# A change to a kernel

A Trainium2 kernel in raw Bass. Each change is traced through the code before it is run; then its result is given, and at the end why.

## The inputs

From the reference program:

~~~python
D_MODEL = 1024
BATCH = 1
SEQ = 512
DEPTH = 2
RW_HEADS = 8
RW_HEAD_DIM = 64
RW_WIDTH = RW_HEADS * RW_HEAD_DIM
RW_DECAY_RANK = 64
RW_ICLR_RANK = 64
RW_GATE_RANK = 128
RW_COLS = 3 * RW_WIDTH + RW_DECAY_RANK + RW_ICLR_RANK + RW_GATE_RANK
RW_GN_EPS = 64e-5
RET_HEADS = 4
RET_QK_DIM = 64
RET_V_DIM = 128
RET_QK_WIDTH = RET_HEADS * RET_QK_DIM
RET_V_WIDTH = RET_HEADS * RET_V_DIM
RET_COLS = 2 * RET_QK_WIDTH + 2 * RET_V_WIDTH
RET_CHUNK = 128
ROPE_BASE = 10000.0
SG_GROUPS = 4
SG_CHUNK = 128
SG_WIDTH = 512
SG_GROUP_DIM = SG_WIDTH // SG_GROUPS
SG_COLS = 2 * SG_WIDTH
N_BRANCH = 3
BRANCH_WIDTH = 512
GATE_COLS = N_BRANCH * D_MODEL
IN_COLS = RW_COLS + RET_COLS + SG_COLS + GATE_COLS
D_FF = 2816
CONV_WIDTH = 3
EPS = 1e-6
DEPTH_2 = 1
MEM_LEN = 256
HEAD_DIM = 64
CONV_CH = D_MODEL // 4
ATTN_HEADS = (3 * D_MODEL // 4) // HEAD_DIM
ATTN_WIDTH = ATTN_HEADS * HEAD_DIM
MIX_WIDTH = CONV_CH + ATTN_WIDTH
IN_WIDTH = 2 * CONV_CH + 3 * ATTN_WIDTH
MEM_HEADS = 4
def setup_inputs(seed=0):
    out = dict(first_inputs(seed))
    for name, value in second_inputs(seed + 1).items():
        if name != "x":
            out[name + "_2"] = value
    return out
def setup_inputs(seed=0):
    import zlib
    import numpy as np
    out = dict(_drawn_inputs(seed))
    spreads = {}
    factors = {'rw_w_up': 8.0,
     'rw_a0': 2.961,
     'rw_k_k': 3.79,
     'rw_k_a': 2.928,
     'rw_lnx_g': 2.936,
     'sg_ln_g': 3.261,
     'sg_ln_b': 5.347,
     'conv_ln_g_2': 3.464,
     'conv_ln_b_2': 4.935,
     'conv_out_g_2': 4.209,
     'xattn_norm_g_2': 8.0,
     'mem_norm_g_2': 8.0,
     'b_group_2': 26.408,
     'b_router_2': 58.08,
     'final_norm_g_2': 7.918,
     'moe_norm_g_2': 8.0}
    for name, (base, spread) in spreads.items():
        noise = np.random.default_rng([zlib.crc32(name.encode()), seed]).standard_normal(out[name].shape)
        drawn = base * np.exp(spread * noise) if base else spread * noise
        out[name] = __import__('jax').numpy.asarray(drawn.astype(out[name].dtype))
    for name, factor in factors.items():
        out[name] = (out[name] * factor).astype(out[name].dtype)
    return out
~~~

## The kernel

This version passes the check below. Parts that the changes do not touch are left out, as marked.

~~~python
from contextlib import ExitStack
import numpy as np
import concourse.bass as bass
from concourse import mybir
F32 = mybir.dt.float32
F32R = mybir.dt.float32r
ALU = mybir.AluOpType
ACT = mybir.ActivationFunctionType
AX = mybir.AxisListType
P = 128
D = 1024
S = 512
KD = D // P
DEPTH = 2
RW_W = 512
RW_T = 14
PAIRS = RW_W // P
C = 64
NCH = S // C
LEVELS = 5
# ... lines 21 to 64 left out
def flat(ap):
    return ap.rearrange("p a b -> p (a b)")
# ... lines 67 to 70 left out
def next_high(nc, T, act, t):
    act.wait_ge(T.sems["next"]["w_full"][0], 16)
    raw = T.w[:, 0, 0:KD * 256].rearrange("p (k c) -> p k c", k=KD)[:, :, t * P:t * P + P]
    nc.scalar.copy(T.next_hi[:, t, :, :], raw).then_inc(T.sems["next"]["w_hi"], 1)
# ... lines 75 to 87 left out
def sem_set(nc, ctx, prefix, names):
    named, every = {}, []
    for n in names.split():
        n, _, k = n.partition("*")
        made = [ctx.enter_context(nc.semaphore(f"{prefix}_{n}{i if k else ''}")) for i in range(int(k or 1))]
# ... lines 93 to 99 left out
FRONT_CHUNKS = 17
FRONT_SEMS = ("w_full*2 w_hi w_lo done half took*2 clock mean_ready "
# ... lines 102 to 107 left out
class FrontWork:
    def __init__(self, nc, T, homes):
        def at(home, skip, name, *shape, dt=F32):
            return over(nc, home + skip * 1024, "front_" + name, *shape, dt=dt)
        y_sg, y_rw, p, alpha, runs, beta, bonus, spare = homes
# ... lines 113 to 138 left out
def front_phase(nc, T, f, stale, weights, layer, R, homes, y_ret, y_sg):
    p, nxt = R.p, T.sems["next"]
    jobs, half = 2 * FRONT_CHUNKS, KD // 2
    col = lambda name, j: T.lc[:, LCOLS[name][0] + j:LCOLS[name][0] + j + 1]
    B = FrontWork(nc, T, homes)
# ... lines 144 to 148 left out
    with ExitStack() as ctx:
        def part(name, *shape, dt=F32):
            return ctx.enter_context(nc.sbuf_tensor(f"front_{name}_{layer}", [P, *shape], dt))
# ... lines 152 to 170 left out
        def _(sync):
# ... lines 172 to 174 left out
            sync.dma_start(R.masks[:, :, :], T.dram["rmask"]).then_inc(f["masks_loaded"], 16)
            sync.dma_start(B.wsT[:, :], T.dram["sg_wT"][ds(layer, 1)].rearrange("l p c -> p (l c)")).then_inc(
                f["sg_loaded"], 16)
            sync.dma_start(B.causal[:, :], T.dram["causal"]).then_inc(f["sg_loaded"], 16)
            sync.dma_start(B.rows[:, :, :].rearrange("p a b -> p (a b)"),
                           T.dram["sg_rows"][ds(layer, 1), 0:2 * S].to_broadcast([P, 2 * S])).then_inc(
                               f["sg_loaded"], 16)
            for c in range(2, FRONT_CHUNKS):
# ... lines 183 to 189 left out
                if c == 10:
                    sync.wait_ge(f["ret_done"], RET_HEADS)
                    sync.dma_start(B.up[:, :], R.up()[:, 0, :]).then_inc(f["prep_loaded"], 16)
# ... lines 193 to 197 left out
        def _(pool):
            def low(n):
# ... lines 200 to 202 left out
                nc.gpsimd.tensor_tensor(split(w_lo, c, t), raw(c, t), split(w_hi, c, t).bitcast(F32),
                                        ALU.subtract).then_inc(f["w_lo"], 1)
# ... lines 205 to 228 left out
        def _(pe):
            def tokens_job(n):
# ... lines 231 to 238 left out
                for m in range(4):
# ... lines 240 to 249 left out
                    if t == 1 and m == 1:
                        mm.then_inc(f["half"], 1)
# ... lines 252 to 319 left out
            def sum_kk(j):
                if j:
                    pe.wait_ge(f["guarded"], j)
                else:
                    pe.wait_ge(f["decay_ready"], PAIRS)
                    pe.wait_ge(f["rate_ready"], PAIRS)
# ... lines 326 to 355 left out
        def _(act):
            def high(n):
# ... lines 358 to 362 left out
                nc.scalar.copy(split(w_hi, c, t), raw(c, t)).then_inc(f["w_hi"], 1)
            def high_h(ks):
                for k in ks:
                    act.wait_ge(f["h_scaled"], k + 1)
                    nc.scalar.copy(B.early_hi[:, k, :], B.scaled(k)).then_inc(f["early_hi"], 1)
            def keep_high_h(ks):
                act.wait_ge(f["done"], Z_JOBS)
                for k in ks:
                    act.wait_ge(f["early_hi"], k + 1)
                    nc.scalar.copy(T.h_hi[:, k, :], B.early_hi[:, k, :].bitcast(F32)).then_inc(f["copied_hi"], 1)
            def take_tokens(n, b):
                c = n // 2
                dst, x = (vt, 2 * b), c - 2
                if c >= 7:
                    dst, x = (v, 2 * b), c - 7
# ... lines 378 to 445 left out
            def take_rk(j):
# ... lines 447 to 449 left out
                nc.scalar.copy(R.bonus[:, j, :], T.ps[7][:, :]).then_inc(f["rk_taken"], 1)
            rsqrt(act, f["r_rooted"], 0, B.r[:, :], T.ps[6][:, :], 1.0 / D, T.eps(EPS))
            for n in range(jobs):
# ... lines 453 to 455 left out
                if token_chunk(c) and t == 1:
                    act.wait_ge(f["half"], TOKEN_CHUNKS.index(c) + 1)
# ... lines 458 to 490 left out
        def _(dve):
# ... lines 492 to 570 left out
            def betas(j):
                kk, beta = R.alpha[:, j, :], R.beta[:, j, :]
# ... lines 573 to 578 left out
            def bonus(j):
# ... lines 580 to 595 left out
            def low_h():
                for k in range(KD):
                    dve.wait_ge(f["early_hi"], k + 1)
                    nc.vector.tensor_tensor(B.early_lo(k), B.scaled(k), B.early_hi[:, k, :].bitcast(F32),
                                            ALU.subtract).then_inc(f["early_lo"], 1)
# ... lines 601 to 610 left out
            for out, first, count in ((one_less_ka, "k_a", 4), (one_less_mu, "mu", 12)):
                columns = T.lc[:, LCOLS[first][0]:LCOLS[first][0] + count]
# ... lines 613 to 625 left out
            link(nc.vector.memset(R.runs[:, :, :, 0:1], 1.0))
# ... lines 627 to 644 left out
            bonus(0)
            betas(1)
            bonus(1)
            guard(3)
            betas(2)
            bonus(2)
            betas(3)
            bonus(3)
            bias_group(2)
            bias_group(3)
            gate_group(2)
            gate_group(3)
def rwkv_chunk_phases(nc, T, pre, rec, R, home, fetch_first):
    U = 2 * PAIRS
    heads = (slice(0, C), slice(C, 2 * C))
    def sb(kb, name, *shape):
        return over(nc, home + kb * 1024, "rec_" + name, *shape)
    def own_buffers(X, units):
        X.LT, X.X, X.XT, X.T1, X.BT0, X.BT1 = (units(n) for n in "LT X XT T1 BT0 BT1".split())
        X.AkT, X.bT, X.kT, X.vT, X.AbrT, X.AkrT = (units(n) for n in "AkT bT kT vT AbrT AkrT".split())
        X.BT = X.BT0, X.BT1
        return X
    spare = iter(range(12))
    weights = T.w.rearrange("p s c -> p (s c)")
    def in_weights(_):
        i = next(spare)
        return weights[:, i * S:i * S + S].rearrange("p (u c) -> p u c", u=U)
    own = iter((86, 88, 90, 92, 94, 96, 98, 100, 102, 116, 118, 120))
    sets = (own_buffers(Named(), lambda n: sb(next(own), n, U, C)), own_buffers(Named(), in_weights))
    M, Rs, Un = sb(122, "M", PAIRS, C), sb(123, "Rs", PAIRS, C), sb(124, "Un", PAIRS, C)
    rmask = R.masks
    def mask(n):
        return rmask[:, n, :].unsqueeze(1).to_broadcast([P, U, C])
    ident = mask(LEVELS + 4)
    def units(bank):
# ... lines 680 to 685 stand in the diff
        with nc.Block() as block:
            @block.sync
            def _(sync):
                if c == 0:
                    fetch_first(sync)
                    clear(sync, rec["stale"])
                else:
# ... lines 693 to 708 stand in the diff
                    nc.gpsimd.memset(M[:, :, :], 0.0)
# ... lines 710 to 716 stand in the diff
                                                ALU.mult).then_inc(pre[s]["bt_ready"], 1)
# ... lines 718 to 804 stand in the diff
        def of_set(t, s):
            return flat(t[:, 2 * s:2 * s + 2, :])
        with nc.Block() as block:
            @block.sync
            def _(sync):
                for s in range(2):
                    clear(sync, pre[s])
            @block.tensor
            def _(pe):
                for n in range(4):
                    now = chunk_tokens(4 * c + n)
                    def add(kind, lhs, rhs, start, stop, which=(0, 1)):
                        for i in range(2):
                            for s in which:
                                for h in range(2):
                                    q = token_half(s, h) if kind in (RIGHT, SOLVED) else heads[h]
                                    mm = nc.tensor.matmul(region(kind, s)[q, i * C:i * C + C], lhs(s, i, h),
                                                          rhs(s, i, h), start=start and i == 0, stop=stop and i == 1)
                        return mm
                    own = lambda a, b: (lambda s, i, h: (a, b)[s][token_half(s, h), 2 * n + i, :])
                    by_token = lambda t: (lambda s, i, h: t[token_half(s, h), 2 * s + i, :])
                    state = lambda s, i, h: M[heads[h], 2 * s + i, :]
                    features = lambda t: (lambda s, i, h: t[heads[h], 2 * s + i, now])
                    A, B = sets
                    values = own(A.vT, B.vT)
                    add(RIGHT, own(A.AkT, B.AkT), values, True, False).then_inc(rec["part_done"], 1)
                    if n:
                        pe.wait_ge(rec["state_ready"], n)
                    pe.wait_ge(rec["part_done"], 3 * n + 1)
                    add(RIGHT, features(R.alpha), state, False, True).then_inc(rec["right_done"], 1)
                    add(CHANGE, own(A.kT, B.kT), values, True, False)
                    if n:
                        pe.wait_ge(rec["y_taken"], 2 * n)
                    add(Y, values, own(A.AkrT, B.AkrT), True, False).then_inc(rec["part_done"], 1)
                    for s in range(2):
                        pe.wait_ge((rec["right_taken"], rec["right_taken_dve"])[s], n + 1)
                        add(SOLVED, own(A.XT, B.XT), by_token(Rs), True, True, (s,)).then_inc(rec["u_done"], 1)
                    pe.wait_ge(rec["part_done"], 3 * n + 2)
                    add(Y, state, features(R.rho), False, False).then_inc(rec["part_done"], 1)
                    pe.wait_ge(rec["u_taken"], n + 1)
                    pe.wait_ge(rec["u_taken_dve"], n + 1)
                    add(CHANGE, own(A.bT, B.bT), by_token(Un), False, True).then_inc(rec["change_done"], 1)
                    pe.wait_ge(rec["part_done"], 3 * n + 3)
                    add(Y, by_token(Un), own(A.AbrT, B.AbrT), False, True).then_inc(rec["y_done"], 1)
            @block.scalar
            def _(act):
                for n in range(4):
                    act.wait_ge(rec["right_done"], n + 1)
                    nc.scalar.copy(of_set(Rs, 0), region(RIGHT, 0)).then_inc(rec["right_taken"], 1)
# ... lines 854 to 856 left out
                    for s in range(2):
                        nc.scalar.copy(R.y[:, 2 * s:2 * s + 2, chunk_tokens(4 * c + n)],
                                       region(Y, s).rearrange("p (j t) -> p j t", j=2)).then_inc(rec["y_taken"], 1)
            @block.vector
            def _(dve):
                for n in range(4):
# ... lines 863 to 874 left out
                    nc.vector.tensor_tensor(M[:, :, :], M[:, :, :],
                                            R.runs[:, :, 4 * c + n, C:C + 1].to_broadcast([P, PAIRS, C]),
                                            ALU.mult).then_inc(rec["state_ready"], 1)
RWKV_PRE_SEMS = "turned turned_taken t1_done t1_taken lt_ready bt_ready dve products masked x_ready xt_ready step_done"
# ... lines 879 to 883 left out
BACK_ORDER = (1, 2, 0)
# ... lines 885 to 896 left out
def back_fetch(T, sems, layer):
    def fetch(sync, c):
        s, full = c % 2, sems["w_full"][c % 2]
        if c < 12:
            part = pick(T.dram["w_merge"], layer, 4 * BACK_ORDER[c // 4] + c % 4)
            sync.dma_start(T.merge_first[:, :] if c == 0 else T.w[:, s, 0:12 * 256], part).then_inc(full, 16)
        elif c < 16:
            for t in range(2):
                sync.dma_start(T.w[:, s, t * KD * P:(t + 1) * KD * P],
                               pick(T.dram["w_out"], layer, 2 * (c - 12) + t)).then_inc(full, 16)
        elif c < 38:
            sync.dma_start(T.w[:, s, 0:KD * 256], pick(T.dram["ffn_up"], layer, c - 16)).then_inc(full, 16)
        else:
            sync.dma_start(T.w[:, s, 0:FT * P], pick(T.dram["ffn_down"], layer, c - 38)).then_inc(full, 16)
# ... lines 911 to 927 left out
def back_phase(nc, T, f, stale, layer, R, y_ret, y_sg, home, gain):
    B = BackWork(nc, home)
# ... lines 930 to 959 left out
    with nc.Block() as block:
        @block.sync
        def _(sync):
            clear(sync, stale)
            clear(sync, nxt)
            sync.dma_start(B.up[:, :], R.up()[:, 1, :]).then_inc(f["loaded"], 16)
# ... lines 966 to 968 left out
            for c in range(3, BACK_CHUNKS):
                sync.wait_ge(f["w_lo"], BACK_LAST[c - 2] + 1)
                fetch(sync, c)
                if c == 13:
                    sync.wait_ge(f["out_done"], PAIRS)
                    sync.dma_start(B.taps[:, :, :], T.dram["ffn_conv"][ds(layer, 1)].rearrange(
                        "l p j c -> p (l j) c")).then_inc(f["taps_loaded"], 16)
                    sync.dma_start(T.ng2[:, :], pick(T.dram["next_gains"], layer + 1)).then_inc(nxt["gains"], 16)
# ... lines 977 to 984 left out
        def _(pool):
            def low(n):
                pool.wait_ge(f["w_hi"], n + 1)
                nc.gpsimd.tensor_tensor(split(B.w_lo, n), raw(n), split(B.w_hi, n).bitcast(F32),
                                        ALU.subtract).then_inc(f["w_lo"], 1)
# ... lines 990 to 992 left out
        def _(pe):
# ... lines 994 to 1006 left out
            def gate_and_branch(i):
# ... lines 1008 to 1014 left out
                tiles = [[t[:, k, :] for k in range(y_tiles[b].start, y_tiles[b].stop)] for t in (B.y_hi, B.y_lo)]
                passes(2 * i + 1, T.ps[bank + 1][:, :], *tiles, every, True, True).then_inc(f["done"], 1)
# ... lines 1017 to 1025 left out
            def out_gates():
                pe.wait_ge(f["loaded"], 16)
                pe.wait_ge(f["rooted"], PAIRS)
# ... lines 1029 to 1031 left out
            def sum_squares(x, first):
                nc.tensor.matmul(T.ps[6][:, :], T.ones[:, :], x, start=first, stop=not first).then_inc(f["x_summed"], 1)
            def out_tile(m):
                n = OUTS + m
                if m == 0:
                    pe.wait_ge(f["gate_done"], PAIRS)
                    pe.wait_ge(f["out_done"], PAIRS)
# ... lines 1039 to 1120 left out
        def _(act):
            def high(n):
                if n < BACK_JOBS:
                    c = back_chunk(n)
                    act.wait_ge(f["w_full"][c % 2], back_loaded(c))
                    nc.scalar.copy(split(B.w_hi, n), raw(n)).then_inc(f["w_hi"], 1)
            def high_y(tiles):
                for k in range(tiles.start, tiles.stop):
                    nc.scalar.copy(B.y_hi[:, k, :], y[k]).then_inc(f["y_hi"], 1)
# ... lines 1130 to 1141 left out
            def high_m(m):
                act.wait_ge(f["added"], 16 + m + 1)
                nc.scalar.copy(B.m_hi[:, m, :], B.merged[:, m, :]).then_inc(f["m_hi"], 1)
# ... lines 1145 to 1159 left out
            for i in range(24):
# ... lines 1161 to 1173 left out
                if i == 9:
                    act.wait_ge(f["out_done"], PAIRS)
# ... lines 1176 to 1214 left out
        def _(dve):
            link = Chain(dve, f["clock"])
            def low_y(tiles, before):
                for n, k in enumerate(range(tiles.start, tiles.stop)):
                    dve.wait_ge(f["y_hi"], before + n + 1)
                    nc.vector.tensor_tensor(B.y_lo[:, k, :], y[k], B.y_hi[:, k, :].bitcast(F32),
                                            ALU.subtract).then_inc(f["y_lo"], 1)
# ... lines 1222 to 1227 left out
            def finish_out(j):
                yj = y_rw[:, j, :]
                dve.wait_ge(f["rooted"], PAIRS + j + 1)
# ... lines 1231 to 1249 left out
            def low_m(m):
                dve.wait_ge(f["m_hi"], m + 1)
                nc.vector.tensor_tensor(B.m_lo[:, m, :], B.merged[:, m, :], B.m_hi[:, m, :].bitcast(F32),
                                        ALU.subtract).then_inc(f["m_lo"], 1)
# ... lines 1254 to 1256 left out
            def add_square(m, n):
                dve.wait_ge(f["x_squared"], n + 1)
                square = B.next_sq if n > m else B.x_sq
                first = square[:, 0, :] if m == 1 else B.sq_sum
                if m > 1:
                    dve.wait_ge(f["sq_added"], m - 1 + (KD - 2) * (n > m))
                nc.vector.tensor_tensor(B.sq_sum, first, square[:, m % 2, :], ALU.add).then_inc(f["sq_added"], 1)
            def convolve(j):
# ... lines 1265 to 1281 left out
                product, hi, lo = B.conv[:, 2 * s, :], B.made_hi[:, j, :], B.made_lo[:, j, :]
                link(nc.vector.tensor_tensor(product, product, B.conv[:, 2 * s + 1, :], ALU.mult))
                link(nc.vector.tensor_copy(hi, product))
                nc.vector.tensor_tensor(lo, product, hi.bitcast(F32), ALU.subtract).then_inc(f["made"], 1)
# ... lines 1286 to 1300 left out
            for m in range(KD):
# ... lines 1302 to 1304 left out
                nc.vector.scalar_tensor_tensor(out=h_lo[:, m, :], in0=xT[:, m, :], scalar=gain[:, m:m + 1],
                                               in1=h_hi[:, m, :].bitcast(F32), op0=ALU.mult,
                                               op1=ALU.subtract).then_inc(f["u_lo"], 1)
# ... lines 1308 to 1317 left out
            for m in range(KD):
# ... lines 1319 to 1321 left out
                nc.vector.scalar_tensor_tensor(out=h_lo[:, m, :], in0=xT[:, m, :], scalar=T.ng[:, m:m + 1],
                                               in1=h_hi[:, m, :].bitcast(F32), op0=ALU.mult,
                                               op1=ALU.subtract).then_inc(f["z_lo"], 1)
                if 1 <= m <= KD - 2:
                    add_square(m, KD + m)
def swap_halves(sync, out, x, sem):
    for first in range(0, P, 32):
        other = first ^ 32
        sync.dma_start(out[first:first + 32], x[other:other + 32]).then_inc(sem, 16)
# ... lines 1331 to 1337 left out
def over(nc, home, name, *shape, dt=F32):
    return nc.alloc_sbuf_tensor_at(f"{name}_{nc.next_id()}", [P, *shape], dt, offset=home).ap()
def shared(nc, ctx, dram):
    def sb(name, *shape):
        return ctx.enter_context(nc.sbuf_tensor(name, [P, *shape], F32))
    T = Named()
    T.dram = dram
    T.xT = sb("xT", KD, S)
    T.hT_home = next_home(nc)
    T.hT = sb("hT", KD, S)
    T.w_home = next_home(nc)
    T.w = sb("w", 2, 12 * 256)
    T.ident, T.head_ones, T.ones = sb("ident", P), sb("head_ones", P), sb("ones", P)
    T.lc, T.scalars, T.g2 = sb("layer_cols", NLCOL), sb("scalars", 4), sb("gains2", NGCOL)
    T.ng = sb("next_gain", KD)
    T.eps = lambda e: T.scalars[:, (EPS, GN_EPS, LN_EPS).index(e):][:, 0:1]
    T.half_17ln2 = T.scalars[:, 3:4]
    T.ps = [ctx.enter_context(nc.psum_tensor(f"bank{i}", [P, 512], F32)) for i in range(8)]
# ... lines 1356 to 1359 left out
    T.h_hi = over(nc, T.hT_home, "h_hi", KD, S, dt=F32R)
    T.h_lo = ctx.enter_context(nc.sbuf_tensor(f"h_lo_{nc.next_id()}", [P, KD, S], F32R))
    T.ng2 = over(nc, next_home(nc) + 133 * 1024, "next_gains", 2 * KD)
    T.next_hi_home = next_home(nc) + 114 * 1024
    T.next_hi = over(nc, T.next_hi_home, "next_hi", 2, KD, P, dt=F32R)
# ... lines 1365 to 1368 left out
def start_phase(nc, T, sems):
    with nc.sbuf_tensor([P, KD, S], F32) as sq, nc.Block() as block:
        @block.sync
        def _(sync):
# ... lines 1373 to 1376 left out
            loads = [(T.scalars[:, :], T.dram["scalars"]), (T.ident[:, :], T.dram["ident4"][:, 0:P]),
                     (T.head_ones[:, :], T.dram["head_ones"]), (T.g2[:, :], T.dram["gains2"])]
            for dst, src in loads:
                sync.dma_start(dst, src).then_inc(sems["loaded"], 16)
# ... lines 1381 to 1409 left out
        def _(dve):
            dve.wait_ge(T.sems["next"]["gains"], 16)
            nc.vector.tensor_tensor(T.ng[:, :], T.ng2[:, 0:KD], T.ng2[:, KD:2 * KD], ALU.mult).then_inc(
                sems["gains_made"], 1)
            dve.wait_ge(sems["gains_made"], 1)
            for k in range(KD):
                dve.wait_ge(sems["z_hi"], k + 1)
                nc.vector.scalar_tensor_tensor(out=T.h_lo[:, k, :], in0=T.xT[:, k, :], scalar=T.ng[:, k:k + 1],
                                               in1=T.h_hi[:, k, :].bitcast(F32), op0=ALU.mult,
                                               op1=ALU.subtract).then_inc(sems["z_lo"], 1)
def block_one(nc, T):
    with ExitStack() as ctx:
        layers(nc, ctx, T)
def layers(nc, ctx, T):
    ss = lambda prefix, names: sem_set(nc, ctx, prefix, names)
    back, start = ss("back", BACK_SEMS), ss("start", START_SEMS)
    front, pre, rec = (ss("front", FRONT_SEMS), (ss("pre0", RWKV_PRE_SEMS), ss("pre1", RWKV_PRE_SEMS)),
                       ss("rec", RWKV_REC_SEMS))
    stale = {"all": start["all"] + back["all"]}
    rec["stale"] = front
    d = T.dram
    start_phase(nc, T, start)
    for layer in range(DEPTH):
        gain = lambda name: T.lc[:, LCOLS[name][0]:LCOLS[name][1]]
        w_in = lambda c: pick(d["w_in"], layer, c)
        with ExitStack() as rw:
            homes = []
            def keep(name, *shape):
                homes.append(next_home(nc))
                return rw.enter_context(nc.sbuf_tensor(f"{name}_{layer}", [P, *shape], F32))
            y_ret, y_sg, y_rw = (keep(n, 4, S) for n in ("y_ret", "y_sg", "y_rw"))
            R = Named()
            R.up = lambda: pick4(d["rw_up"], layer)
            R.p = keep("rw_p", RW_T, S)
            R.alpha, R.runs = keep("rw_alpha", PAIRS, S), keep("rw_runs", PAIRS, NCH, C + 1)
            rw.enter_context(nc.sbuf_tensor(f"rw_gap_{layer}", [P, S - PAIRS * NCH], F32))
            R.beta, R.bonus = keep("rw_beta", PAIRS, S), keep("rw_bonus", PAIRS, S)
            T.merge_first = over(nc, homes[0] + 104 * 1024, "merge_first", 12 * 256)
            R.masks = over(nc, homes[0] + 131 * 1024 + 256, "rw_masks", LEVELS + 5, C)
            R.rho, R.kappa = R.p[:, 0:4, :], R.p[:, 4:8, :]
            R.y = y_rw
            rest = next_home(nc)
            with nc.sbuf_tensor(f"front_spare_{layer}", [P, 28 * 256], F32):
                front_phase(nc, T, front, stale, w_in, layer, R, (*homes[1:8], rest), y_ret, y_sg)
            rwkv_chunk_phases(nc, T, pre, rec, R, homes[0], lambda sync: back_fetch(T, back, layer)(sync, 0))
            with nc.sbuf_tensor(f"back_rest_{layer}", [P, 47 * 256], F32):
                back_phase(nc, T, back, rec, layer, R, y_ret, y_sg, homes[0], gain("norm2_g"))
    T.after_layers = back
MID_CHUNKS = 31
MID_JOBS = 2 * MID_CHUNKS
MID_TOKENS = (3, 6, 9, 15, 16, 17, 18)
MEM_K, MEM_V, OUT_2, CROSS, CROSS_OUT = 22, 30, 38, 46, 54
PAIR_JOBS = (4, 8, 10, 14, 16, 20)
TURNED = tuple(n for first in PAIR_JOBS for n in (first, first + 1))
V_JOBS = (7, 13, 19)
ATT_PAIRS = 6
ATT_STEPS = tuple(range(8, 22)) + (23, 24, 25, 26, 28, 29, 30, 31, 33, 34)
ATT_VALUES = tuple(ATT_STEPS[4 * g] for g in range(1, ATT_PAIRS)) + (35,)
TAPS_FIRST, TAPS_STEPS = 6, 15
BAND = 3 * P + S
MID_SEMS = ("w_full*2 w_hi w_lo done took*2 tables_loaded band_loaded conv_loaded mem_loaded clock "
            "x_squared x_summed first_rooted both_summed both_rooted r_ready x_scaled "
            "angles tables scaled_tables swapped*2 half_rotated cos_done rotated r_turned r_taken "
            "mem_hi mem_lo mem_squared mem_summed mem_rooted mem_turned mem_taken "
            "scored masked maxed exped normed_act inverted normed swung swung_act swung_dve summed "
            "a_kept a_squared a_added a_total a_rooted a_hi a_lo early_lo "
            "gate_scaled gate_sig tapped conv_done conv_summed centred var_summed conv_rooted conv_scaled conv_silu "
# ... lines 1477 to 1481 left out
class MidWork:
    def __init__(self, nc, T, home):
        def at(skip, name, *shape, dt=F32):
            return over(nc, home + int(skip * 1024), "mid_" + name, *shape, dt=dt)
# ... lines 1486 to 1498 left out
        self.mem_lo = [over(nc, T.w_home + (12 * s + KD) * 1024, "mid_mem_lo", 4, MEM_LEN, dt=F32R) for s in (0, 1)]
# ... lines 1500 to 1506 left out
class Routing:
    def __init__(self, nc, T, home):
        E, G = N_EXPERTS, N_GROUPS
        top = [home]
        def at(skip, name, *shape, dt=F32):
            return over(nc, home + int(skip * 1024), "moe_" + name, *shape, dt=dt)
        def then(name, *shape, dt=F32):
            made = over(nc, top[0], "moe_" + name, *shape, dt=dt)
# ... lines 1515 to 1523 left out
        self.before, self.slots = then("before", P), then("slots", SLOTS)
# ... lines 1525 to 1547 left out
def mid_phase(nc, T, f, stale, home, M, moe):
    B = MidWork(nc, T, home)
# ... lines 1550 to 1552 left out
    xT, half = T.xT, KD // 2
    z_hi, z_lo = T.h_hi, T.h_lo
    gain = lambda name, k: T.g2[:, GCOLS[name][0] + k:GCOLS[name][0] + k + 1]
    heads = (slice(0, 64), slice(64, P))
# ... lines 1557 to 1581 left out
    with nc.Block() as block:
        @block.sync
        def _(sync):
# ... lines 1585 to 1587 left out
            sync.dma_start(B.pos[:, :], T.dram["positions"].to_broadcast([P, S])).then_inc(f["tables_loaded"], 16)
# ... lines 1589 to 1592 left out
            for c in range(2, MID_CHUNKS):
# ... lines 1594 to 1602 left out
                if c == OUT_2 // 2 + 2:
                    sync.wait_ge(f["done"], OUT_2)
                    for dst, src in ((M.wr[:, :, :], T.dram["router_w"]),
# ... lines 1606 to 1608 left out
                        sync.dma_start(dst, src).then_inc(f["route_loaded"], 16)
# ... lines 1610 to 1615 left out
        def _(pool):
            def low(n):
                if n >= 2:
                    pool.wait_ge(f["w_hi"], n - 1)
                nc.gpsimd.tensor_tensor(split(B.w_lo, n), raw(n), split(B.w_hi, n).bitcast(F32),
                                        ALU.subtract).then_inc(f["w_lo"], 1)
# ... lines 1622 to 1649 left out
        def _(pe):
            def columns(n, bank, hi, lo, ks, start, stop):
                first, last = ks[0], ks[-1]
# ... lines 1653 to 1744 left out
            def scores(g, s):
# ... lines 1746 to 1751 left out
                else:
                    pe.wait_ge(f["masked"], 8 * g + 4)
# ... lines 1754 to 1758 left out
            def swing(g, u):
                if u == 0:
                    pe.wait_ge(f["masked"], 8 * g + 8)
# ... lines 1762 to 1816 left out
            def cross_scores(h):
                first = 2 + 2 * (h % 2)
# ... lines 1819 to 1996 left out
        def _(act):
            def high(n):
                if n < MID_JOBS:
# ... lines 2000 to 2004 left out
                    nc.scalar.copy(split(B.w_hi, n), raw(n)).then_inc(f["w_hi"], 1)
            def root(sem, before, out, sums, scale, eps):
                rsqrt(nc.scalar, f[sem], before, out, sums, scale, T.eps(eps))
            def take(n):
                c, t = n // 2, n % 2
                bank = T.ps[t]
                if n < 4:
                    nc.scalar.copy(B.ag[:, n, :], bank[:, :]).then_inc(f["took"][t], 1)
                elif n in TURNED:
                    nc.scalar.copy(pair(n), bank[:, :]).then_inc(f["took"][t], 1)
# ... lines 2015 to 2029 left out
                elif CROSS <= n < CROSS_OUT:
                    nc.scalar.copy(B.q[:, n - CROSS, :], bank[:, :]).then_inc(f["took"][t], 1)
# ... lines 2032 to 2056 left out
            def take_swung(g, u):
                for j in (0, 2):
                    act.wait_ge(f["swung"], 8 * g + 4 * u + j + 1)
                    nc.scalar.copy(B.pT[:, u, j, :], T.ps[2 + j][:, :]).then_inc(f["swung_act"], 1)
            def put(g):
                act.wait_ge(f["summed"], g + 1)
                if g < 3:
                    nc.scalar.copy(B.a[:, g, :], T.ps[6][:, :]).then_inc(f["a_kept"], 1)
# ... lines 2065 to 2082 left out
            def cross_take(h):
                act.wait_ge(f["x_swung"], 2 * h + 1)
                nc.scalar.copy(B.x_pT[:, h % 2, 0, :], T.ps[6][:, :]).then_inc(f["x_swung_act"], 1)
            def cross_high(h):
                for e in range(2):
                    act.wait_ge(f["x_out"], 2 * h + e + 1)
                    nc.scalar.copy(T.h_hi[:, 2 * h + e, :], T.ps[2 + 2 * (h % 2) + e][:, :]).then_inc(f["o_hi"], 1)
# ... lines 2090 to 2100 left out
            def high_tile(k):
                act.wait_ge(f["tile_turned"], k + 1)
                nc.scalar.copy(M.tile(M.h_hi, k), T.ps[2 + k % 3][:, :].rearrange("p (m c) -> p m c", m=4)).then_inc(
# ... lines 2104 to 2106 left out
            for n in range(MID_JOBS):
# ... lines 2108 to 2131 left out
                if n == 5:
                    act.wait_ge(f["r_turned"], 1)
                    nc.scalar.copy(B.r_col[:, :], T.ps[5][:, 0:4]).then_inc(f["r_taken"], 1)
# ... lines 2135 to 2138 left out
                if n == 7:
                    act.wait_ge(f["mem_turned"], 1)
                    nc.scalar.copy(B.rm_col[:, :], T.ps[5][:, 0:2]).then_inc(f["mem_taken"], 1)
# ... lines 2142 to 2164 left out
                if n == 32:
                    for t in range(2):
                        act.wait_ge(f["conv_normed"], t + 1)
                        nc.scalar.copy(T.h_hi[:, t, :], acc[:, t, :]).then_inc(f["conv_hi"], 1)
# ... lines 2169 to 2201 left out
                if n == MID_JOBS - 2:
                    act.wait_ge(f["logits_summed"], last)
                    nc.scalar.copy(M.lgT[0:W, :], T.ps[6][0:W, :]).then_inc(f["logits_taken"], 1)
# ... lines 2205 to 2210 left out
        def _(dve):
# ... lines 2212 to 2251 left out
            def low_mem():
                for k in range(KD):
                    dve.wait_ge(f["mem_hi"], k + 1)
                    nc.vector.scalar_tensor_tensor(out=mem_lo(k), in0=B.mem[:, k, :], scalar=gain("mem_norm_g_2", k),
                                                   in1=B.mem_hi[:, k, :].bitcast(F32), op0=ALU.mult,
                                                   op1=ALU.subtract).then_inc(f["mem_lo"], 1)
# ... lines 2258 to 2267 left out
            def mask_scores(g, s):
                if g == 0 and s == 0:
                    dve.wait_ge(f["band_loaded"], 16)
                for u in range(2):
                    for m in (2 * s, 2 * s + 1):
                        dve.wait_ge(f["scored"], 4 * g + m + 1)
                        nc.vector.tensor_tensor_reduce(
                            out=B.sc[:, u, m, :], in0=T.ps[2 + 2 * (m % 2) + u][:, :],
                            in1=B.band[:, P * (3 - m):P * (3 - m) + S], scale=1.0, scalar=-3e38, op0=ALU.add,
                            op1=ALU.max, accum_out=B.st[:, g % 2, 0, 4 * u + m:4 * u + m + 1]).then_inc(f["masked"], 1)
                    dve.wait_ge(f["masked"], 8 * g + 4 * s + 2 * u + 2)
# ... lines 2279 to 2535 left out
def experts_phase(nc, T, sems, stale, M, quads, first_quad, first=False):
# ... lines 2537 to 2541 left out
    with nc.Block() as block:
# ... lines 2543 to 2548 left out
        def in_loop(eng, n, first=0):
# ... lines 2550 to 2599 left out
        def _(pe):
# ... lines 2601 to 2666 left out
            def turn(g, s, b):
                pe.wait_ge(sems["made"], g + 1)
                for f in range(4):
                    mm = nc.tensor.transpose(up_banks[0][:, f * P:f * P + P], mid[:, f * P:f * P + P],
                                             T.ident[:, :])
                mm.then_inc(sems["mid_turned"], 1)
                for m in range(4):
                    mm = nc.tensor.transpose(y_banks[1][:, m * P:m * P + P],
                                             sel[:, s, m, W2 * b:W2 * b + W2].bitcast(F32), T.ident[:, :])
                mm.then_inc(sems["selT_done"], 1)
# ... lines 2677 to 2872 left out
def block_two(nc, T, out):
    stored = T.sems["stored"]
    gain = lambda name: T.g2[:, GCOLS[name][0]:GCOLS[name][1]]
    with ExitStack() as ctx:
        mid, moe = sem_set(nc, ctx, "mid", MID_SEMS), sem_set(nc, ctx, "moe", MOE_SEMS)
        home = next_home(nc)
        ctx.enter_context(nc.sbuf_tensor("mid_rest", [P, 134 * 256 - 64], F32))
# ... lines 2880 to 2898 left out
        T = shared(nc, ctx, dram)
        T.sems = shared_sems(nc, ctx)
# ... lines 2901 to 2943 left out
def layout(a):
# ... lines 2945 to 2959 left out
    first = np.arange(RW_T, RW_T + 20)
# ... lines 2961 to 2979 left out
    tiles = weight_chunks(a["w_in_2"][0], P).reshape(-1, P, KD, P)
# ... lines 2981 to 3005 left out
def kernel(**inputs):
# ... lines 3007 to 3010 left out
    dram = {name[3:]: nc.dram_tensor(name, a.shape, mybir.dt.from_np(a.dtype), kind="ExternalInput").ap()
# ... lines 3012 to 3016 left out
~~~

## The check

Each version is built for the chip and then run in the instruction-level simulator with its race detector on. The run must end, and the outputs must be finite and agree with the reference within bounds. A version can fail by a data race, a semaphore race, a deadlock, NaN or inf, wrong values, a read of memory that it has not written, or a refusal by the build. The simulator fills memory that was never written with NaN and refuses most reads of bytes that still belong to an earlier tile. The race detector takes semaphore waits and drains, with what follows from them, as order. Queue order serves between TensorE's matmuls and transposes, except in the row-tile case below; on another engine it does not order a compute instruction's write after an earlier compute instruction's read, whatever the distance. It also counts as data races, when nothing orders them, two engines on one PSUM bank and 32-partition quadrant, reads included; two matmuls from different row tiles of one tiling mode into one bank and quadrant; and two Pool instructions in which different Q7 cores both read or both write the same 16 partitions, the cores being counted from each operand's start partition. A wait on an engine's compute instruction covers its earlier compute instructions. Most reads of SBUF or PSUM bytes last written under another tensor's name are refused, padding included.

## Change 1, to the kernel above

~~~diff
--- before.py
+++ after.py
@@ -680,6 +680,7 @@
         return T.ps[bank][:, :].rearrange("p (u c) -> p u c", u=U)
     def chunk_tokens(n):
         return slice(n * C, n * C + C)
+    rho_alpha = over(nc, home + 24 * 1024, "rec_rho_alpha", 2, RW_T, S)
     def token_half(s, h):
         return heads[h ^ s]
     for c in range(NCH // 4):
@@ -693,16 +694,25 @@
                     clear(sync, rec)
             @block.scalar
             def _(act):
-                for n in range(3):
-                    for s, B in enumerate(sets):
-                        act.wait_ge(pre[s]["turned"], n + 1)
-                        nc.scalar.copy(flat((B.bT, B.kT, B.vT)[n][:, :, :]), T.ps[4 * s + n][:, :]).then_inc(
-                            pre[s]["turned_taken"], 1)
+                def take_turned(k, s):
+                    t = (sets[s].bT, sets[s].kT, sets[s].vT)[k]
+                    act.wait_ge(pre[s]["turned"], k + 1)
+                    for e in range(2):
+                        for h in range(2):
+                            src = T.ps[4 * s + k % 2][heads[e], :].rearrange("p (i m h c) -> p i m h c", i=2, m=2, h=2)
+                            dst = t[token_half(s, h), :, :].rearrange("p (m e i) c -> p e i m c", m=2, e=2, i=2)
+                            nc.scalar.copy(dst[:, e, :, :, :], src[:, :, :, h, :]).then_inc(pre[s]["turned_taken"], 1)
+                take_turned(0, 0)
+                take_turned(0, 1)
                 for lev in range(LEVELS):
                     for s, B in enumerate(sets):
+                        if lev == 0:
+                            take_turned(1, s)
                         act.wait_ge(pre[s]["t1_done"], lev + 1)
-                        nc.scalar.copy(flat(B.T1[:, :, :]), T.ps[4 * s + 3][:, :]).then_inc(
+                        nc.scalar.copy(flat(B.T1[:, :, :]), T.ps[4 * s + 2][:, :]).then_inc(
                             pre[s]["t1_taken"], 1)
+                        if lev == 1:
+                            take_turned(2, s)
             @block.gpsimd
             def _(pool):
                 if c == 0:
@@ -710,7 +720,7 @@
                 for lev in range(LEVELS):
                     for s, B in enumerate(sets):
                         if lev == 0:
-                            pool.wait_ge(pre[s]["lt_ready"], 1)
+                            pool.wait_ge(pre[s]["lt_ready"], 2)
                         if lev >= 2:
                             pool.wait_ge(pre[s]["t1_done"], lev - 1)
                         nc.gpsimd.tensor_tensor(B.BT[lev % 2][:, :, :], B.LT[:, :, :], mask(3 + lev),
@@ -718,87 +728,102 @@
             @block.vector
             def _(dve):
                 links = [Chain(dve, pre[s]["dve"]) for s in range(2)]
-                def take_product(s, n):
-                    B = sets[s]
-                    dve.wait_ge(pre[s]["products"], n + 2)
-                    nc.vector.tensor_tensor((B.AkT, B.AbrT, B.AkrT)[n][:, :, :], units(4 * s + n), mask(min(n, 1)),
-                                            ALU.mult).then_inc(pre[s]["masked"], 1)
+                def masked_half(out, s, bank, part, n):
+                    src = T.ps[4 * s + bank][:, :].rearrange("p (u k c) -> p u k c", u=4, k=2)[:, :, part, :]
+                    wide = rmask[:, n, :].unsqueeze(1).to_broadcast([P, 4, C])
+                    u = 4 * (bank % 2)
+                    return nc.vector.tensor_tensor(out[:, u:u + 4, :], src, wide, ALU.mult)
+                def take_late(half):
+                    for s, B in enumerate(sets):
+                        dve.wait_ge(pre[s]["products"], 2)
+                        masked_half(B.AkT, s, half, 1, 0)
+                        masked_half(B.AkrT, s, half, 0, 1)
                 for s, B in enumerate(sets):
                     dve.wait_ge(pre[s]["products"], 1)
-                    nc.vector.tensor_tensor(B.LT[:, :, :], units(4 * s + 3), mask(0), ALU.mult).then_inc(
-                        pre[s]["lt_ready"], 1)
+                    for half in range(2):
+                        masked_half(B.LT, s, 2 + half, 1, 0).then_inc(pre[s]["lt_ready"], 1)
                 for s, B in enumerate(sets):
-                    dve.wait_ge(pre[s]["lt_ready"], 1)
+                    dve.wait_ge(pre[s]["lt_ready"], 2)
                     links[s](nc.vector.tensor_tensor(B.XT[:, :, :], B.LT[:, :, :], mask(2), ALU.mult))
                     nc.vector.tensor_tensor(B.XT[:, :, :], ident, B.XT[:, :, :], ALU.subtract).then_inc(
                         pre[s]["xt_ready"], 1)
                     dve.wait_ge(pre[s]["xt_ready"], 1)
                     nc.vector.transpose(flat(B.X[:, :, :]), flat(B.XT[:, :, :])).then_inc(pre[s]["x_ready"], 1)
-                for s in range(2):
-                    take_product(s, 0)
+                    for half in range(2):
+                        masked_half(B.AbrT, s, 2 + half, 0, 1).then_inc(pre[s]["masked"], 1)
                 for lev in range(LEVELS):
+                    if lev == LEVELS - 1:
+                        take_late(1)
                     for s, B in enumerate(sets):
                         dve.wait_ge(pre[s]["step_done"], lev + 1)
                         if lev < LEVELS - 1:
-                            nc.vector.tensor_tensor(B.X[:, :, :], B.X[:, :, :], units(4 * s),
+                            nc.vector.tensor_tensor(B.X[:, :, :], B.X[:, :, :], units(4 * s + 3),
                                                     ALU.subtract).then_inc(pre[s]["x_ready"], 1)
                         else:
                             dve.wait_ge(pre[s]["xt_ready"], LEVELS)
-                            nc.vector.tensor_tensor(B.XT[:, :, :], B.XT[:, :, :], units(4 * s), ALU.subtract)
+                            nc.vector.tensor_tensor(B.XT[:, :, :], B.XT[:, :, :], units(4 * s + 3), ALU.subtract)
                     if lev < LEVELS - 1:
                         for s, B in enumerate(sets):
                             dve.wait_ge(pre[s]["x_ready"], lev + 2)
                             nc.vector.transpose(flat(B.XT[:, :, :]), flat(B.X[:, :, :])).then_inc(
                                 pre[s]["xt_ready"], 1)
-                        take_product(lev % 2, 1 + lev // 2)
+                    if lev == LEVELS - 2:
+                        take_late(0)
             @block.tensor
             def _(pe):
-                def unit_order():
-                    return ((s, n, h) for n in range(U) for s in range(2) for h in range(2))
-                def of(t, s, n, h):
-                    return t[heads[h], 2 * s + n % 2, chunk_tokens(4 * c + n // 2)]
-                def product(bank, lhs, rhs):
-                    for s, n, h in unit_order():
-                        mm = nc.tensor.matmul(T.ps[4 * s + bank][token_half(s, h), n * C:n * C + C], of(lhs, s, n, h),
-                                              of(rhs, s, n, h), start=True, stop=True)
-                        if n == U - 1 and h == 1:
-                            mm.then_inc(pre[s]["products"], 1)
-                def turn(bank, src):
-                    for s, n, h in unit_order():
-                        mm = nc.tensor.matmul(T.ps[4 * s + bank][token_half(s, h), n * C:n * C + C], of(src, s, n, h),
-                                              T.ident[heads[h], heads[h]], start=True, stop=True)
-                        if n == U - 1 and h == 1:
-                            mm.then_inc(pre[s]["turned"], 1)
-                value = R.p[:, 8:12, :]
-                product(3, R.beta, R.alpha)
-                for bank, src in enumerate((R.beta, R.kappa, value)):
-                    turn(bank, src)
-                for bank, (lhs, rhs) in enumerate(((R.kappa, R.alpha), (R.beta, R.rho), (R.kappa, R.rho))):
+                def products(first_bank, lhs):
+                    for n in range(U):
+                        now, bank, at = chunk_tokens(4 * c + n // 2), first_bank + n // 4, n % 4 * 2 * C
+                        for s in range(2):
+                            j = 2 * s + n % 2
+                            for h, q in enumerate(heads):
+                                mm = nc.tensor.matmul(T.ps[4 * s + bank][token_half(s, h), at:at + 2 * C],
+                                                      lhs[q, j, now], rho_alpha[q, :, j, now], start=True, stop=True)
+                            if n == U - 1:
+                                mm.then_inc(pre[s]["products"], 1)
+                def turn(k, src):
                     for s in range(2):
-                        pe.wait_ge(pre[s]["turned_taken"], bank + 1)
-                    product(bank, lhs, rhs)
+                        for i in range(2):
+                            for m in range(2):
+                                tokens = slice((4 * c + 2 * m) * C, (4 * c + 2 * m + 2) * C)
+                                at = (2 * i + m) * P
+                                mm = nc.tensor.transpose(T.ps[4 * s + k % 2][:, at:at + P], src[:, 2 * s + i, tokens],
+                                                         T.ident[:, :])
+                        mm.then_inc(pre[s]["turned"], 1)
+                products(2, R.beta)
+                turn(0, R.beta)
+                turn(1, R.kappa)
                 for lev in range(LEVELS):
                     for s, B in enumerate(sets):
                         pe.wait_ge(pre[s]["bt_ready"], lev + 1)
                         pe.wait_ge(pre[s]["x_ready"], lev + 1)
                         if lev == 0:
-                            pe.wait_ge(pre[s]["lt_ready"], 1)
+                            pe.wait_ge(pre[s]["lt_ready"], 2)
+                            pe.wait_ge(pre[s]["masked"], 1)
                         for n in range(U):
                             for q in heads:
-                                mm = nc.tensor.matmul(T.ps[4 * s + 3][q, n * C:n * C + C], B.BT[lev % 2][q, n, :],
+                                mm = nc.tensor.matmul(T.ps[4 * s + 2][q, n * C:n * C + C], B.BT[lev % 2][q, n, :],
                                                       B.X[q, n, :], start=True, stop=True)
                         mm.then_inc(pre[s]["t1_done"], 1)
                     for s, B in enumerate(sets):
                         pe.wait_ge(pre[s]["t1_taken"], lev + 1)
                         pe.wait_ge(pre[s]["xt_ready"], lev + 1)
                         if lev == 0:
-                            pe.wait_ge(pre[s]["masked"], 1)
+                            pe.wait_ge(pre[s]["masked"], 2)
                         lhs, rhs = (B.XT, B.T1) if lev < LEVELS - 1 else (B.T1, B.XT)
                         for n in range(U):
                             for q in heads:
-                                mm = nc.tensor.matmul(T.ps[4 * s][q, n * C:n * C + C], lhs[q, n, :],
+                                mm = nc.tensor.matmul(T.ps[4 * s + 3][q, n * C:n * C + C], lhs[q, n, :],
                                                       rhs[q, n, :], start=True, stop=True)
                         mm.then_inc(pre[s]["step_done"], 1)
+                    if lev == 0:
+                        for s in range(2):
+                            pe.wait_ge(pre[s]["turned_taken"], 4)
+                        turn(2, R.p[:, 8:12, :])
+                    if lev == 2:
+                        for s in range(2):
+                            pe.wait_ge(pre[s]["turned_taken"], 12)
+                        products(0, R.kappa)
         RIGHT, SOLVED, CHANGE, Y = range(4)
         def region(kind, s):
             return T.ps[kind + 4 * s][:, 0:2 * C]
~~~

### Trace

1. The diff, hunk by hunk.
 - New view `rho_alpha = over(nc, home + 24 * 1024, "rec_rho_alpha", 2, RW_T, S)`.
 - ACT: `take_turned(k, s)` makes four copies of 64 partitions each, from bank 4s+k%2 into bT, kT and vT, and increments `turned_taken` four times. T1 is now read from bank 4s+2.
 - Pool: the level-0 wait becomes `lt_ready` >= 2.
 - DVE: `masked_half` reads half-banks. LT and AbrT come from banks 4s+2 and 4s+3, AkT and AkrT from banks 4s+0 and 4s+1. The X updates read bank 4s+3.
 - PE: `products(first_bank, lhs)` uses a 128-column moving operand from `rho_alpha`. `turn(k, src)` uses full 128x128 transposes. T1 goes to bank 4s+2 and the step to bank 4s+3. `turn(2, ...)` comes after level 0 and `products(0, ...)` after level 2.

2. Address of `rho_alpha`. `homes[0]` is the start of y_ret. The three y tensors take 4*512*4 = 8 KiB each, so rw_p starts at home+24 KiB. It is 14*512*4 = 28 KiB and ends at home+52 KiB, where rw_alpha begins (8 KiB). In `rho_alpha[q, :, j, now]`, index 0 is at 24 KiB + 2j KiB, which is rw_p[:, j], i.e. rho. Index 1 is 28 KiB further, rw_alpha[:, j]. With j at most 3 the addresses hit exactly the intended numbers. The view ends at home+80 KiB, inside the kept tensors and before the own-set buffers at 86 KiB. Geometry closes.

3. Operand form. The moving AP is 64 partitions by [7168, 2],[1, 64]; the later dimension steps within a partition row, and 7168 elements is below the 16-bit limit the Trainium skill gives under SBUF. The output is 64 partitions by 128 fp32, at = 0, 128, 256 or 384, inside a 2 KiB bank. Legal.

4. Who wrote those bytes, and under which name? `over` calls `nc.alloc_sbuf_tensor_at(f"{name}_{nc.next_id()}", ...)`, so `rho_alpha` is a separate tensor, unlike `R.rho = R.p[:, 0:4, :]`, which is a view of rw_p. The rho values reach the old code through `features(R.rho)` (rw_p's name) and alpha through `R.alpha` (rw_alpha's name). Since that passing code reads them under those names, they were last written under those names in `front_phase`. `rho_alpha` is created inside `rwkv_chunk_phases`, after `front_phase`. Its only use in the diff is as the matmul operand; no printed line writes it, and a new name cannot occur in the untouched parts. The first PE work of the chunk block at c = 0 is `products(2, R.beta)`: n = 0, s = 0, j = 0, h = 0 reads `rho_alpha[0:64, :, 0, 0:64]`. These bytes are last written under rw_p_0 and rw_alpha_0. The stated check refuses such a read.

5. Is there an alias in the printed code that escapes this in the same way? `R.masks` is filled by a DMA under its own name and read under it. `T.merge_first` is the DMA destination in `back_fetch`. `T.h_hi` over hT is written by ACT copies into `T.h_hi`. The in-weights set is a rearranged `T.w`, not an alias, and is written before it is read. None shows a read through a name that did not do the last write. The finding of step 4 stands.

6. Product layout. For n = 0..3 the bank is first_bank, for n = 4..7 it is first_bank+1. `masked_half` has u = 4*(bank % 2): 0 for banks 0 and 2, 4 for 1 and 3. Part 0 is rho, part 1 alpha. LT takes beta with alpha under mask 0, AbrT beta with rho under mask 1, AkT kappa with alpha under mask 0, AkrT kappa with rho under mask 1. This matches the removed pairs.

7. Turns. Transpose (i, m) places tokens of chunks 2m and 2m+1 on the two partition halves e, with columns (i m h c). The unit is 2*chunk+i = 4m+2e+i, which is the destination split `(m e i)`. Source and destination slices are both p i m c. The values agree with the old n = 2*chunk+i.

8. `turned_taken`. Each take adds 4 per set: 4 after beta, 8 after kappa, 12 after value. PE waits for 4 before `turn(2)` rewrites banks 0 and 4, which is the beta take. It waits for 12 before `products(0)` rewrites banks 0, 1, 4, 5. ACT does the value take in level 1, after `turned` = 3, which PE issues after level 0. No cycle.

9. Banks 2 and 3. LT half 0 and AbrT half 0 read bank 4s+2; PE waits for `lt_ready` 2 and `masked` 1 before T1 writes it. AbrT half 1 is `masked` 2, awaited before the step writes bank 4s+3. At level 1, T1 follows `t1_taken` 1, and `x_ready` 2 covers the subtract that read bank 4s+3. At level 4, `x_ready` reaches 1+4 = 5. `xt_ready` also reaches 5, so the final subtract's wait for `LEVELS` is met.

10. Late products. `products` reaches 2 after level 2; `take_late(0)` comes after level 3 on DVE and `take_late(1)` follows at the start of level 4. PE does not write banks 0 or 1 afterwards in this block, and DVE does not need them to release level 3. Row tiles: within `products`, the two heads write different partition halves of a bank, so no two row tiles share a quadrant there. The later reuses pass through the DVE or ACT waits of steps 8 and 9.

11. Ranking. The semaphores, banks and arithmetic close, and nothing printed suggests a build refusal for an overlapping allocation, since `over` already overlays live tensors. What remains is certain on every schedule: the first product matmul in layer 0 reads through `rec_rho_alpha` bytes that rw_p and rw_alpha last wrote. The forecast is a refused read of memory belonging to another tensor.

Verdict before the run: it reads memory that it has not written, or goes out of bounds (chance of passing: 6 in 100).

### Result

The version read memory that it had not written, or went out of bounds.

~~~text
RuntimeError: Attempt to read data for sbuf tensor rec_rho_alpha_2393_2394 (id: 86) accessed memory that's potentially conflicting with
  - rw_p_0 (line 1464, 
~~~

## Trying a fix

Step 4 of the trace found this fault. The message names `rec_rho_alpha_2393_2394` (id 86) as the reader and `rw_p_0` (line 1464) as a conflicting owner; it is cut after that. A repair needs one allocated tensor through which rho and alpha are both written and read.

~~~diff
--- before.py
+++ after.py
@@ -681,5 +681,5 @@
     def chunk_tokens(n):
         return slice(n * C, n * C + C)
-    rho_alpha = over(nc, home + 24 * 1024, "rec_rho_alpha", 2, RW_T, S)
+    rho_alpha = lambda q, j, now: R.p_alpha[q, j:j + RW_T + 1:RW_T, now]
     def token_half(s, h):
         return heads[h ^ s]
@@ -779,5 +779,5 @@
                             for h, q in enumerate(heads):
                                 mm = nc.tensor.matmul(T.ps[4 * s + bank][token_half(s, h), at:at + 2 * C],
-                                                      lhs[q, j, now], rho_alpha[q, :, j, now], start=True, stop=True)
+                                                      lhs[q, j, now], rho_alpha(q, j, now), start=True, stop=True)
                             if n == U - 1:
                                 mm.then_inc(pre[s]["products"], 1)
@@ -1466,6 +1466,8 @@
             R = Named()
             R.up = lambda: pick4(d["rw_up"], layer)
-            R.p = keep("rw_p", RW_T, S)
-            R.alpha, R.runs = keep("rw_alpha", PAIRS, S), keep("rw_runs", PAIRS, NCH, C + 1)
+            R.p_alpha = keep("rw_p_alpha", RW_T + PAIRS, S)
+            R.p, R.alpha = R.p_alpha[:, 0:RW_T, :], R.p_alpha[:, RW_T:RW_T + PAIRS, :]
+            homes.append(homes[3] + RW_T * S * 4)
+            R.runs = keep("rw_runs", PAIRS, NCH, C + 1)
             rw.enter_context(nc.sbuf_tensor(f"rw_gap_{layer}", [P, S - PAIRS * NCH], F32))
             R.beta, R.bonus = keep("rw_beta", PAIRS, S), keep("rw_bonus", PAIRS, S)
~~~

Rows j and j+14 of one 18-row tensor are rho and alpha; j = 3 ends at row 17. The 36 KiB equal the former 28 plus 8, and the appended home keeps all eight entries passed to `front_phase`, so no address moves. The moving operand keeps its 2 by 64 shape. The risks are the stepped slice, left-out uses that need a tensor rather than a view, and a fault hidden behind the first read. The semaphore and bank order of the trace holds, so passing is likelier than not. Chance of passing: 80 in 100.

The patched version passed the check.

The run confirms that the refused read is gone and that the stepped slice builds; the patched version was not run on a chip. The patch only quiets the check: the operand still starts at the same address and steps by 14 * 512 = 7168 elements, so the same bytes are read, now under the name of the tensor that holds them. It adds no order and gives up no part of the change. "A repair needs one allocated tensor" is too strong: two 64-column matmuls through `R.rho` and `R.alpha` would also avoid the mixed read, but drop the wide operand. That the front and back phases work with `R.p` and `R.alpha` as views rested in part on left-out lines; the pass bears it out.

## Why change 1 failed

The deciding rule is the stated check: most reads of SBUF or PSUM bytes last written under another tensor's name are refused, and this matmul operand's read is one of them. Before the change, `features(R.rho)` and `features(R.alpha)` read each region through the name that `front_phase` had filled (inferred, since those lines are left out).

By the code, the failing address arithmetic selects the intended rho and alpha bytes, in a block after the front phase. The objection is therefore the checker's only; the version was not run on a chip.

On a chip. Only the checker objects to this; by the code and the pages no harm to the result on a chip follows (not run).

The trace in hindsight. The forecast before the first run was right, and step 4 decided it. Step 2's sums hold: 24 + 28 = 52 KiB and 24 + 56 = 80 KiB. Step 4's claim about who last wrote the bytes rested on left-out `front_phase` lines, inferred from later reads; the message bears it out for `rw_p_0`, while `rw_alpha_0` stays likely. The patched version's pass agrees with steps 3 and 6 to 10, whose semaphores, banks and layout it leaves unchanged. No second fault showed.

To carry over. When a change reads bytes through another tensor's name, as with a new `over` view, check that they were last written under the name that reads them; correct addresses alone do not satisfy this check.
